# A change to a kernel

A Trainium2 kernel in raw Bass. Each change is traced through the code before it is run; then its result is given, and at the end why.

## The inputs

From the reference program:

~~~python
D_MODEL = 1024
BATCH = 1
SEQ = 256
DEPTH = 2
GRID_W = 64
CTX_LEN = 256
HEAD_DIM = 64
MLA_HEADS = D_MODEL // (2 * HEAD_DIM)
MLA_Q_RANK = 3 * D_MODEL // 8
MLA_KV_RANK = D_MODEL // 4
MLA_NOPE = HEAD_DIM
MLA_ROPE = HEAD_DIM // 2
MLA_QK = MLA_NOPE + MLA_ROPE
MLA_V = HEAD_DIM
NA_HEADS = D_MODEL // (2 * HEAD_DIM)
NA_WIN_ROWS = 8
NA_WIN_COLS = 16
D_IN = MLA_Q_RANK + MLA_KV_RANK + MLA_ROPE + 3 * NA_HEADS * HEAD_DIM
ROPE_THETA = 10000.0
Q_BLOCK = 128
CONV_WIDTH = 31
PEER_HEADS = 8
PEER_N_KEYS = 128
PEER_N_EXPERTS = PEER_N_KEYS * PEER_N_KEYS
PEER_TOPK = 16
PEER_KEY_DIM = 256
PEER_TOKEN_BLOCK = 128
EPS = 1e-6
CHUNK = 64
RMS_EPS = 1e-6
D_FF = 2816
DA_HEADS = 4
DA_HEAD_DIM = 64
DA_V_DIM = 2 * DA_HEAD_DIM
DA_WIDTH = DA_HEADS * DA_V_DIM
ML_HEADS = 4
ML_QK_DIM = 64
ML_V_DIM = 128
ML_WIDTH = ML_HEADS * ML_V_DIM
ML_CONV = 4
ML_QK_COLS = 2 * ML_HEADS * ML_QK_DIM
MIX_WIDTH = DA_WIDTH + ML_WIDTH
SPLIT_IDX = tuple(int(s) for s in np.cumsum(COLS)[:-1])
def setup_inputs(seed=0):
    out = dict(first_inputs(seed))
    for name, value in second_inputs(seed + 1).items():
        if name != "x":
            out[name + "_2"] = value
    return out
def setup_inputs(seed=0):
    import zlib
    import numpy as np
    out = dict(_drawn_inputs(seed))
    spreads = {}
    factors = {'g_norm1': 2.741,
     'mla_g_qa': 8.0,
     'mla_g_kva': 4.627,
     'mla_g_q': 8.0,
     'mla_g_k': 8.0,
     'na_g_q': 8.0,
     'na_g_k': 8.0,
     'na_rpb': 6.724,
     'conv_b_pw1': 18.234,
     'conv_b_ln': 8.297,
     'ml_conv_b_2': 7.95,
     'g_norm2': 3.027,
     'conv_b_dw': 8.0,
     'conv_g_ln': 2.979,
     'conv_b_pw2': 3.104}
    for name, (base, spread) in spreads.items():
        noise = np.random.default_rng([zlib.crc32(name.encode()), seed]).standard_normal(out[name].shape)
        drawn = base * np.exp(spread * noise) if base else spread * noise
        out[name] = jnp.asarray(drawn.astype(out[name].dtype))
    for name, factor in factors.items():
        out[name] = (out[name] * factor).astype(out[name].dtype)
    return out
~~~

## The kernel

This version passes the check below. Parts that the changes do not touch are left out, as marked.

~~~python
import math
from collections import namedtuple
from contextlib import ExitStack
import numpy as np
import concourse.bass as bass
from concourse import mybir
F32 = mybir.dt.float32
F32R = mybir.dt.float32r
U32 = mybir.dt.uint32
ALU = mybir.AluOpType
ACT = mybir.ActivationFunctionType
AX_X = mybir.AxisListType.X
P = 128
D = 1024
KC = D // P
T = 256
# ... lines 17 to 26 left out
FF_TILES = 2816 // P
# ... lines 28 to 37 left out
HALF = D // 2
BANKS = 8
# ... lines 40 to 44 left out
PICKS = H * TB * TOPK
# ... lines 46 to 87 left out
class Plan:
# ... lines 89 to 116 left out
    def products(self, period, times=1, tiles=None):
        uses = self.rotate(self.bank_pos, self.bank_uses, period, times, self.bank_set)
        self.bank_pos += period
        out = []
        for k, u in enumerate(uses):
            if tiles is not None and tiles[k] is not None:
                t = tiles[k]
                out.append(Product(u.unit, u.first, u.per, True, t.unit, t.first, t.per))
            else:
                out.append(Product(u.unit, u.first, u.per, False, u.unit, self.bank_ready[u.unit] + 1 +
                                   sum(o.unit == u.unit and not o.on_tile for o in out if o.bank == u.unit),
                                   0))
        for b in range(BANKS):
            own = [k for k, o in enumerate(out) if o.bank == b and not o.on_tile]
            for k in own:
                out[k] = out[k]._replace(ready_per=len(own))
            self.bank_ready[b] += len(own) * times
        return out
# ... lines 135 to 157 left out
def make_plan():
    plan = Plan()
# ... lines 160 to 162 left out
    def ada_products(part, tiles, banks, turn_bank):
        before, plan.bank_set = plan.bank_set, banks
        rows = plan.products(len(tiles) // 4, 1, tiles[3::4])
        plan.bank_set = [turn_bank]
        out["ada", part] = tiles, rows, plan.product(tiles[-1])
        plan.bank_set = before
# ... lines 169 to 203 left out
    plan.bank_set = ALL_BANKS
    for step in a["order"]:
        a[step] = plan.product()
    plan.bank_set = STREAM_BANKS
# ... lines 208 to 222 left out
        plan.bank_set = PEER_BANKS
# ... lines 224 to 240 left out
        plan.bank_set = STREAM_BANKS
# ... lines 242 to 246 left out
    a["pw1"] = plan.products(4, 2, a["t_pw1"][1::2])
# ... lines 248 to 252 left out
    out["conv"] = a
    out["end", ("conv", 0)] = plan.index
    peer(1)
    def ffn(f):
        a = {"norm": [plan.product() for _ in range(4)]}
# ... lines 258 to 264 stand in the diff
        ffn(2 * l)
        a = {"norm": [plan.product() for _ in range(4)]}
        a["t_z"] = plan.tiles(8, 2)
        a["z"] = plan.products(8, 2, a["t_z"])
        a["t_gate"] = plan.tiles(1)[0]
# ... lines 270 to 274 left out
        plan.bank_set = ALL_BANKS
        for step in a["order"]:
            a[step] = plan.product()
# ... lines 278 to 282 left out
        plan.bank_set = STREAM_BANKS
# ... lines 284 to 289 left out
def bass_two_blocks(nc, stream, x_cols, ctx_cols, cols_in, const_in, tab_attn, tab_mix, rpb_windows, keys_in, gain_rows,
                    experts_u, experts_v, out):
    plan, PL = make_plan()
    exp_scale_m = QK ** -0.5
    exp_scale_n = NOPE ** -0.5
    with ExitStack() as ctx:
        def sb(name, shape, dt=F32):
            return ctx.enter_context(nc.sbuf_tensor(name, shape, dt))
        def sem(name):
            return ctx.enter_context(nc.semaphore(name))
        weights = sb("weights", [P, SLOTS, D])
        h_res = sb("h_res", [P, KC, T])
        sq = sb("sq", [P, KC * T])
# ... lines 303 to 310 stand in the diff
        con = sb("con", [P, NCON])
        mod = sb("mod", [P, LAYERS, 48, 2])
        gain = sb("gain", [P, 5, KC])
        cond = sb("cond", [P, KC, COL_WIDTH])
        mod_rows = sb("mod_rows", [P, 4, HALF])
        rstd = sb("rstd", [P, 2, T])
        small = sb("small", [P, 256])
        arena = sb("arena", [P, T * NKEY])
        ps = ctx.enter_context(nc.psum_tensor("ps", [P, 8, 512], F32))
        h_tok = h_res[:, :, :].rearrange("p c t -> p (c t)").rearrange("p (b n) -> p b n", b=TB)
        x_tok = sq[:, :].rearrange("p (b n) -> p b n", b=TB)
        row_root = sb("row_root", [P, 4, TB])
        stat = sb("stat", [P, 3, 32])
        raw_max, neg_max, row_sum = stat[:, 0], stat[:, 1], stat[:, 2]
        da_stat = small[:, 0:8 * AHEAD].rearrange("p (b n) -> p b n", b=AHEAD)
        def bank(pr):
            return ps[:, pr.bank, :]
# ... lines 328 to 359 left out
        hn_buf = [sq[:, :], A["a2"][:, 0:KC * T]]
# ... lines 361 to 366 left out
        R = carve([("keys", 2 * H * NKEY), ("hb", TB * D), ("q", LEAD * 2 * T), ("s", LEAD * TB * 2 * NKEY),
                   ("s2", TB * 2 * NKEY), ("tv", 64), ("ti", 64), ("tf", 64), ("cand", TB * 256), ("cand2", TB * 256),
                   ("bv", 32), ("bp", 32), ("ab", 128), ("eq", TB * 256), ("res", 64), ("inv", 1), ("idx", PICKS),
                   ("gate", PICKS), ("raw", PICKS), ("act", PICKS), ("w", PICKS), ("diag", DIAGS * P),
                   ("u", U_RING * D), ("v", V_RING * D)])
# ... lines 372 to 387 left out
        expert = R["idx"].bitcast(U32)
        gate, act_raw, act_out, act_w = R["gate"], R["raw"], R["act"], R["w"]
        diag = R["diag"].rearrange("p (r n) -> p r n", r=DIAGS)
        u_ring = R["u"].rearrange("p (r n) -> p r n", r=U_RING)
        v_ring = R["v"].rearrange("p (r n) -> p r n", r=V_RING)
# ... lines 393 to 398 stand in the diff
        acc = V["acc"].rearrange("p (c t) -> p c t", c=KC)
        sig = V["sg"].rearrange("p (b t) -> p b t", b=4)
        pw_tmp = V["tmp"].rearrange("p (b t) -> p b t", b=2)
        M = carve([("z", 16 * T), ("vd", TB * 512), ("vl", TB * 512), ("tab", 6 * T), ("rt", 2 * 2 * T),
                   ("sh", AHEAD * 2 * T), ("pr", AHEAD * 2 * T), ("dif", AHEAD * T), ("pt", 2 * 2 * T), ("y", KC * T),
# ... lines 404 to 428 left out
                 (P, A["kn"], NOPE, "na_g_k")]
        W_BASE, F_BASE = {}, {}
        for f in range(2 * LAYERS):
            F_BASE[f] = FF_TILES * f
            W_BASE["ffn", f] = FF_TILES * f
# ... lines 434 to 441 stand in the diff
        lo_first = sem("lo_first")
        part_used = sem("part_used")
        a_hi_ready = sem("a_hi_ready")
        a_lo_ready = sem("a_lo_ready")
        bank_ready = [sem(f"bank_ready{b}") for b in range(BANKS)]
        bank_taken = [sem(f"bank_taken{b}") for b in range(BANKS)]
# ... lines 448 to 479 left out
        v_landed = [sem(f"v_landed{r}") for r in range(V_RING)]
        dot_done = sem("dot_done")
        gelu_done = sem("gelu_done")
        weighed = sem("weighed")
        diag_ready = sem("diag_ready")
# ... lines 485 to 490 stand in the diff
        tap_done = sem("tap_done")
        centred = sem("centred")
        conv_act = sem("conv_act")
        lam_sum = sem("lam_sum")
# ... lines 495 to 525 left out
        def wait_product(eng, pr, i=0, back=0):
            sems = tile_done if pr.on_tile else bank_ready
            eng.wait_ge(sems[pr.unit], pr.ready_per * i + (pr.ready - back * pr.ready_per))
        def wait_taken(eng, pr, i=0):
            eng.wait_ge(bank_taken[pr.bank], pr.use + pr.per * i)
# ... lines 531 to 536 left out
        def taken(ins, pr):
            ins.then_inc(bank_taken[pr.bank], 1)
# ... lines 539 to 554 left out
        def _(sp):
# ... lines 556 to 563 left out
            while k < len(loads):
                if isinstance(loads[k][0], list):
                    uses, times, first = loads[k]
                    with sp.Fori(0, times) as i:
# ... lines 568 to 583 left out
                if groups > 1:
                    with sp.Fori(0, groups) as i:
# ... lines 586 to 599 left out
        def _(pool):
            def attn():
# ... lines 602 to 607 left out
                for b in range(TB):
# ... lines 609 to 611 left out
                    pool.tensor_tensor(nb[:, b], nb[:, b], mask.to_broadcast([P, T // GRID_W, H, GRID_W]), ALU.add).then_inc(nb_ready, 1)
            def peer(l):
                base = PICKS * l
                for n in range(GROUPS + 1):
                    if n < GROUPS:
                        if n % SPAN == 0:
                            pool.wait_ge(expert_ready, CHOICES * l + n // SPAN + 1)
                        for k in range(SPAN * n, SPAN * (n + 1)):
                            if base + k >= U_RING:
                                pool.wait_ge(dot_done, base + k - U_RING + 1)
# ... lines 622 to 625 left out
                    if n:
                        for k in range(SPAN * (n - 1), SPAN * n):
                            if base + k >= V_RING:
                                pool.wait_ge(v_used, base + k - V_RING + 1)
# ... lines 630 to 639 left out
        def _(act):
# ... lines 641 to 653 left out
            act.activation(cond[:, :, 0], col("c", 0, KC), ACT.Silu).then_inc(cond_ready, 1)
            act.activation(cond[:, :, 1], col("c_ctx", 0, KC), ACT.Silu).then_inc(cond_ready, 1)
# ... lines 656 to 672 left out
            def square_input(src, key):
                act.activation(sq[:, :], src, ACT.Square).then_inc(squares_ready, 1)
# ... lines 675 to 684 left out
            def shift(key, dst, shift_col):
                for c in range(KC):
                    act.wait_ge(scaled_ready, FEEDS[key] - KC + c + 1)
                    act.activation(dst(c), dst(c), ACT.Identity, bias=shift_col(c)).then_inc(a_ready, 1)
            def split_high(key, pl, i, o, used=None):
                t, turn = stream_tile(pl, i, o)
                act.wait_ge(slot_loaded[t.unit], 16 * value(t, turn))
                for half in range(2):
                    if used is not None:
                        used[half]()
                    part = slice(HALF * half, HALF * (half + 1))
                    act.activation(w_hi[:, o % 2, part], weights[:, t.unit, part], ACT.Copy).then_inc(hi_ready, 1)
# ... lines 697 to 717 left out
            def post_rows(s, done, count, halved):
                act.wait_ge(done, count)
# ... lines 720 to 723 left out
            def split_high_input(f, pl, gain_col):
                for c in range(KC):
# ... lines 726 to 729 left out
                    else:
                        act.wait_ge(a_lo_ready, A_BASE["ffn", f] + j + 1)
                    act.activation(a_hi[:, c, :], bank(pr)[:, T * i:T * (i + 1)], ACT.Copy,
                                   scale=gain_col(c)).then_inc(a_hi_ready, 1)
            def start_split(key, pl):
                if PART_BASE[key]:
                    act.wait_ge(part_used, PART_BASE[key])
                split_high(key, pl, 0, 0)
                split_high(key, pl, 0, 1)
            def pre_norm(pr, key):
                act.wait_ge(h_ready, UPDATES[BEFORE[key]])
# ... lines 741 to 745 left out
            def attn():
# ... lines 747 to 755 left out
                act.activation(sq[:, 0:3 * T], A["cq"], ACT.Square).then_inc(latent_sq, 1)
                act.activation(sq[:, 3 * T:3 * T + 2 * S2], A["ckv"], ACT.Square).then_inc(latent_sq, 1)
# ... lines 758 to 764 left out
                for b in range(4):
                    act.activation(vn[:, b, :], ps[:, b, :], ACT.Copy).then_inc(vn_ready, 1)
# ... lines 767 to 803 left out
                def exps(i):
# ... lines 805 to 807 left out
                    if h < H:
                        ins = act.activation(probs[:, i % AHEAD, :], bank(pr), ACT.Exp, scale=exp_scale_m,
                                             bias=neg_max[:, i:i + 1], accum_out=row_sum[:, i:i + 1])
                        taken(ins, pr)
# ... lines 812 to 814 left out
                for what, i in softmax_order(4 * H, 4):
# ... lines 816 to 818 left out
                    elif what == "T":
                        dst = p_turn[i // 2 % 4][:, :, P * (i % 2):P * (i % 2 + 1)]
                        copy_product(pr, dst, bank(pr).rearrange("p (k t) -> p k t", k=4))
                    else:
                        copy_product(pr, oT[:, i, :], bank(pr)[:, 0:T])
            def peer(l):
                pl = PL["peer", l]
                key = f"peer{l}"
                base = PICKS * l
                act.wait_ge(h_ready, UPDATES[BEFORE[key]])
                act.dma_start(R["keys"], keys_in[l]).then_inc(keys_loaded, 16)
                square_input(h_res[:, :, :].rearrange("p c t -> p (c t)"), key)
                if l == 0:
                    ada_copy(2, 0)
                root(pl["norm"], key)
                if l == 0:
                    ada_copy(2, 1)
                shift(key, lambda c: a_in[:, c, :], lambda c: mod[:, l, 24 + c, 0:1])
# ... lines 837 to 848 left out
                def gelu(n):
                    part = slice(SPAN * n, SPAN * (n + 1))
                    act.wait_ge(dot_done, base + SPAN * (n + 1))
                    act.activation(act_out[:, part], act_raw[:, part], ACT.Gelu).then_inc(gelu_done, 1)
                def diagonals(n):
                    act.wait_ge(weighed, GROUPS * l + n + 1)
                    for k in range(SPAN * n, SPAN * (n + 1)):
                        if base + k >= DIAGS:
                            act.wait_ge(v_used, base + k - DIAGS + 1)
                        act.activation(diag[:, k % DIAGS, :], const("ident"), ACT.Copy,
                                       scale=act_w[:, k:k + 1]).then_inc(diag_ready, 1)
                query(0)
                for j, pr in enumerate(pl["rows"]):
                    wait_product(act, pr)
                    ins = act.activation(h_rows[:, j // 2, HALF * (j % 2):HALF * (j % 2 + 1)], bank(pr), ACT.Copy)
                    taken(ins, pr)
# ... lines 865 to 886 left out
                for b in range(TB):
                    act.wait_ge(v_used, base + PICKS - TOPK * (TB - 1 - b))
                    for half in range(2):
                        act.activation(y_rows[:, 2 * b + half, :], ps[:, 2 * b + half, :], ACT.Copy) \
                            .then_inc(y_copied, 1)
            def conv_phase():
# ... lines 893 to 896 left out
                with act.Fori(0, 2) as i:
                    for q, pr in enumerate(pl["pw1"]):
                        wait_product(act, pr, i)
                        act.wait_ge(bank_taken[pr.bank], i * pr.per + (pr.use - 1))
# ... lines 901 to 906 left out
                act.activation(sq[:, :], V["acc"], ACT.Square).then_inc(centred, 1)
                inverse_root(pl["var"], rstd[:, 0, :], D)
                act.preload_act_table(ACT.Silu)
                for c in range(KC):
                    act.wait_ge(centred, 3 + c)
                    act.activation(a_in[:, c, :], acc[:, c, :], ACT.Silu, bias=col("b_ln", c)).then_inc(conv_act, 1)
                act.preload_act_table_set(ROOT_SET)
            def ffn(f):
# ... lines 915 to 918 left out
                    act.dma_start(gains_post, gain_rows).then_inc(gains_loaded, 16)
                start_split(("ffn", f), pl)
                pre_rows(s)
                act.preload_act_table(ACT.Silu)
                split_high_input(f, pl, lambda c: col("gains", 48 * l + 32 * j + c))
# ... lines 924 to 946 stand in the diff
                        step(q, i)
                step(0, 5)
                act.preload_act_table_set(ROOT_SET)
                post_rows(s, part_used, base + PARTS["ffn", f], True)
            def mix(l):
# ... lines 952 to 956 left out
                for j in (0, 2):
                    pr = pl["norm"][j]
                    wait_product(act, pr)
                    for c in (2 * j, 2 * j + 1):
                        ins = act.activation(a_in[:, c, :], bank(pr)[:, T * (c % 2):T * (c % 2 + 1)], ACT.Copy,
# ... lines 962 to 964 left out
                    taken(ins, pr)
                    wait_taken(act, pr)
                    act.sem_inc(a_ready, 1)
                act.wait_ge(lam_sum, l + 1)
                act.activation(small[:, 34:36], small[:, 32:34], ACT.Exp).then_inc(lam_exp, 1)
                with act.Fori(0, 2) as i:
# ... lines 971 to 977 left out
                for b in range(4):
                    dst = vd[:, b, :] if b < 2 else vl[:, b - 2, :]
                    act.activation(dst, ps[:, b, :], ACT.Copy).then_inc(v_mix, 1)
                act.wait_ge(ml_conv, l + 1)
                act.activation(M["cv"], M["cv"], ACT.Silu).then_inc(ml_silu, 1)
# ... lines 983 to 1001 left out
                for h in range(ML_H):
                    pr = pl["spread", h]
                    act.wait_ge(ml_arg_ready, 4 * l + h + 1)
                    taken(act.activation(ml_emn[:, h % 2, :], bank(pr)[:, T:2 * T], ACT.Exp), pr)
# ... lines 1006 to 1013 left out
                act.activation(sq[:, :], M["y"], ACT.Square).then_inc(y_sq, 1)
                for c, pr in enumerate(pl["sub"]):
                    inverse_root(pr, sq[:, 512 * c:512 * (c + 1)], P)
# ... lines 1017 to 1023 left out
        def _(pe):
            def claim(pr, i=0):
                if pr.use > 1:
                    pe.wait_ge(bank_taken[pr.bank], pr.use - 1 + pr.per * i)
            def loaded(t, i=0):
                pe.wait_ge(slot_loaded[t.unit], 16 * value(t, i))
            def finish(ins, pr):
                ins.then_inc(bank_ready[pr.bank], 1)
            def wt(t, k, a=0, b=P):
                return weights[:, t.unit, k * P + a:k * P + b]
            def linear(t, dst, rhs, i=0, start=True, chunks=None, a=0, b=P):
                loaded(t, i)
                for k in range(KC):
                    if chunks is not None:
                        pe.wait_ge(a_ready, chunks - KC + k + 1)
                    ins = pe.matmul(dst, wt(t, k, a, b), rhs(k), start=(k == 0), stop=(k == KC - 1))
                return ins
            def sum_squares(pr, src, n, key=None, rows=P, ones=None):
                claim(pr)
# ... lines 1043 to 1045 left out
                finish(ins, pr)
            def norm(pr, key):
                pe.wait_ge(squares_ready, NORMS[key] + 1)
                sum_squares(pr, lambda k: sq[:, k * T:(k + 1) * T], KC)
            def ada_block(part, q, i=0):
                tiles, rows, _ = PL["ada", part]
                pr = rows[q]
                claim(pr, i)
                for m, t in enumerate(tiles[4 * q:4 * q + 4]):
                    loaded(t, i)
                    for j in range(2):
                        k = 2 * m + j
                        rows = slice(COL_WIDTH * (k % COL_GROUPS), COL_WIDTH * (k % COL_GROUPS + 1))
                        ins = pe.matmul(bank(pr)[rows, :], cond[:, k, :], weights[:, t.unit, HALF * j:HALF * (j + 1)],
                                        start=(k < COL_GROUPS), stop=(k >= KC - COL_GROUPS), skip_group_check=True)
                    ins.then_inc(tile_done[t.unit], 1)
            def ada_turn(part, q, i=0):
                _, rows, turned = PL["ada", part]
                wait_taken(pe, rows[q], i)
                for c in range(4):
                    at = i * (8 * len(rows)) + (8 * q + 2 * c)
                    dst = bank(turned)[:, at:at + 2] if isinstance(at, int) else bank(turned)[:, bass.ds(at, 2)]
# ... lines 1068 to 1095 left out
            def attn():
# ... lines 1097 to 1135 left out
                for j in range(4):
# ... lines 1137 to 1146 left out
                    if j < 3:
                        finish(ins, pr)
                for t in pl["t_kvup"]:
                    loaded(t)
                for h in range(H):
                    pr = pl["kup"][h]
                    claim(pr)
# ... lines 1154 to 1156 left out
                    finish(ins, pr)
                for b in range(4):
                    pr = pl["vm"][b]
                    claim(pr)
# ... lines 1161 to 1166 left out
                    if b < 3:
                        finish(ins, pr)
# ... lines 1169 to 1175 left out
                def rope(products, src):
                    for c, pr in enumerate(products):
                        claim(pr)
                        finish(pe.matmul(bank(pr)[NOPE:QK, :], const("rot_mla", slice(NOPE, QK)), src(c),
# ... lines 1180 to 1188 left out
                claim(PL["ada", 1][2])
# ... lines 1190 to 1204 left out
                for what, i in pl["order"]:
                    pr = pl[what, i]
                    if what == "S":
# ... lines 1208 to 1212 left out
                        claim(pr)
# ... lines 1214 to 1218 left out
                        finish(pe.matmul(bank(pr), q, k, start=True, stop=True), pr)
# ... lines 1220 to 1223 left out
                    else:
                        wait_taken(pe, pl["T", 4 * i + 3])
                        claim(pr)
                        v, hh = (vm, 2 * i) if 2 * i < H else (vn, 2 * i - H)
                        for k in range(4):
                            for e in range(2):
                                ins = pe.matmul(bank(pr)[64 * e:64 * (e + 1), 0:T],
                                                v[:, k, 64 * (hh + e):64 * (hh + e + 1)],
                                                p_turn[(2 * i + e) % 4][:, k, :], start=(k == 0), stop=(k == 3),
                                                skip_group_check=True)
                        finish(ins, pr)
                wait_taken(pe, pl["O", H - 1])
                for m, t in enumerate(pl["t_out"]):
                    pr = pl["out"][m]
                    claim(pr)
                    linear(t, bank(pr)[:, 0:T], lambda k: oT[:, k, :]).then_inc(tile_done[t.unit], 1)
            def zero_y(s):
# ... lines 1241 to 1244 left out
                for b in range(4):
                    pe.matmul(ps[:, b, :], const("zeros"), con[:, 0:HALF], start=True, stop=False,
                              skip_group_check=True)
            def turn_rows(s, products, chunks):
                pe.wait_ge(scaled_first, s + 1)
                pe.wait_ge(scaled_second, s + 1)
                for j, pr in enumerate(products):
                    turn(pr, [(bank(pr)[:, T * i + P * b:T * i + P * (b + 1)],
                               scaled_rows(s)[:, b, P * c:P * (c + 1)], P)
                              for i, c in enumerate(chunks(j)) for b in range(TB)])
            def half_split(half, t, turn, count):
                if half == 0:
# ... lines 1257 to 1263 stand in the diff
                        half_split(k // 4, t, turn, count)
# ... lines 1265 to 1276 stand in the diff
                    half_split(half, t, turn, count)
                    cut = slice(HALF * half, HALF * (half + 1))
                    for tb in range(TB):
                        at = slice(P * tb, P * (tb + 1))
                        for v, w in ((v_hi, w_hi), (v_lo, w_hi), (v_hi, w_lo)):
                            ins = pe.matmul(ps[:, 2 * tb + half, :], v[:, b, at], w[:, o % 2, cut],
                                            start=False, stop=False, skip_group_check=True)
                    ins.then_inc(part_used, 1)
            def peer(l):
                pl = PL["peer", l]
                base = PICKS * l
                if l == 0:
                    claim(PL["ada", 2][2])
# ... lines 1290 to 1296 left out
                def query(h):
                    for t, pr in zip(pl["t_query"][2 * h:2 * h + 2], pl["query"][h]):
                        claim(pr)
                        linear(t, bank(pr)[:, 0:T], lambda k: a_in[:, k, :]).then_inc(tile_done[t.unit], 1)
                def keys(h):
                    pr = pl["keys"][h]
                    claim(pr)
# ... lines 1304 to 1309 left out
                    finish(ins, pr)
                def values(n):
                    b = n % PER_HEAD // SPAN
                    for k in range(SPAN * n, SPAN * (n + 1)):
                        pe.wait_ge(diag_ready, base + k + 1)
                        pe.wait_ge(v_landed[k % V_RING], landed(l, k, V_RING))
                        for half in range(2):
                            ins = pe.matmul(ps[:, 2 * b + half, :], diag[:, k % DIAGS, :],
                                            v_ring[:, k % V_RING, HALF * half:HALF * (half + 1)],
                                            start=(k == TOPK * b), stop=(k == PICKS - 1 - TOPK * (TB - 1 - b)),
                                            skip_group_check=True)
# ... lines 1321 to 1354 left out
            def conv_phase():
# ... lines 1356 to 1358 left out
                with pe.Fori(0, 2) as i:
                    for q, pr in enumerate(pl["pw1"]):
                        claim(pr, i)
# ... lines 1362 to 1365 left out
                claim(PL["ada", 3][2])
# ... lines 1367 to 1370 left out
                sum_squares(pl["var"], lambda k: sq[:, k * T:(k + 1) * T], KC)
                pe.wait_ge(conv_act, KC)
                for m, t in enumerate(pl["t_pw2"]):
                    pr = pl["pw2"][m]
                    claim(pr)
                    linear(t, bank(pr)[:, 0:T], lambda k: a_in[:, k, :]).then_inc(tile_done[t.unit], 1)
            def ffn(f):
                pl = PL["ffn", f]
                s = BLOCKS.index(("ffn", f))
                base = W_BASE["ffn", f]
                if s:
                    zero_y(s)
                turn_rows(s, pl["norm"], lambda j: (j, j + 4))
# ... lines 1384 to 1394 stand in the diff
                first(0, 0, A_BASE["ffn", f])
                if s == 0:
                    zero_y(s)
                with pe.Fori(0, 5) as i:
                    for q in range(4):
# ... lines 1400 to 1404 left out
            def mix(l):
# ... lines 1406 to 1408 left out
                with pe.Fori(0, 2) as i:
                    for t, pr in zip(pl["t_z"], pl["z"]):
                        claim(pr, i)
                        linear(t, bank(pr)[:, 0:T], lambda k: a_in[:, k, :], i).then_inc(tile_done[t.unit], 1)
                t, pr = pl["t_gate"], pl["gate"]
                claim(pr)
# ... lines 1415 to 1418 left out
                for tiles, y0 in ((pl["t_vd"], 0), (pl["t_vl"], 2)):
                    for m, t in enumerate(tiles):
                        loaded(t)
                        for j in range(2):
                            k = 2 * m + j
                            for b in range(TB):
                                ins = pe.matmul(ps[:, y0 + b, :], a_in[:, k, P * b:P * (b + 1)],
                                                weights[:, t.unit, 512 * j:512 * (j + 1)],
                                                start=(k == 0), stop=(k == KC - 1), skip_group_check=True)
                        ins.then_inc(tile_done[t.unit], 1)
                wait_taken(pe, pl["z"][7], 1)
                for c, pr in enumerate(pl["rope"]):
                    claim(pr)
                    finish(pe.matmul(bank(pr), const("rot_da"), z[:, 2 * c:2 * c + 2, :], start=True, stop=True), pr)
                pe.wait_ge(da_roped, l + 1)
                pe.wait_ge(v_mix, 4 * (l + 1))
                for what, i in pl["order"]:
                    pr = pl[what, i]
                    if what == "S":
                        h, qb = i // 2, i % 2
                        claim(pr)
# ... lines 1440 to 1446 left out
                        finish(ins, pr)
# ... lines 1448 to 1451 left out
                    else:
                        wait_taken(pe, pl["T", 2 * i + 1])
                        claim(pr)
# ... lines 1455 to 1457 left out
                        finish(ins, pr)
# ... lines 1459 to 1463 left out
                for h in range(ML_H):
                    pr = pl["spread", h]
                    claim(pr)
                    finish(pe.matmul(bank(pr), const("sel", slice(0, ML_H), P * h, P * (h + 1)),
# ... lines 1468 to 1470 left out
                    claim(pr)
# ... lines 1472 to 1474 left out
                    finish(ins, pr)
                    wait_taken(pe, pr)
                    pr = pl["num", h]
                    claim(pr)
# ... lines 1479 to 1484 left out
                    finish(ins, pr)
                pe.wait_ge(y_sq, l + 1)
                for c, pr in enumerate(pl["sub"]):
                    sum_squares(pr, lambda k, c=c: sq[:, 512 * c:512 * (c + 1)], 1)
                pe.wait_ge(y_ready, l + 1)
                for k, t in enumerate(pl["t_out"]):
                    loaded(t)
                    for b in range(TB):
                        for half in range(2):
                            ins = pe.matmul(ps[:, 2 * b + half, :], y_t[:, k, P * b:P * (b + 1)],
                                            weights[:, t.unit, HALF * half:HALF * (half + 1)],
                                            start=(k == 0), stop=(k == KC - 1), skip_group_check=True)
# ... lines 1497 to 1502 left out
        def _(dve):
# ... lines 1504 to 1537 left out
            def split_low(key, pl, i, o):
                t, _ = stream_tile(pl, i, o)
                period = len(pl["t_body"])
                for half in range(2):
                    dve.wait_ge(hi_ready, i * (2 * period) + (2 * (SPLIT_BASE[key] + o) + half + 1))
# ... lines 1543 to 1546 left out
            def split_low_input(key, pl, gain_col):
                for c in range(KC):
                    i, j = c // 4, c % 4
                    pr = pl["norm"][j]
                    dve.wait_ge(a_hi_ready, A_BASE[key] + c + 1)
# ... lines 1552 to 1556 left out
                    else:
                        taken(ins, pr)
                        wait_taken(dve, pr)
                        dve.sem_inc(a_lo_ready, 1)
# ... lines 1561 to 1569 left out
            def post_rows(s):
# ... lines 1571 to 1576 left out
                for b in range(TB):
                    link(dve.scalar_tensor_tensor(out=x_tok[:, b, :], in0=y_tok(b), scalar=row_root[:, 3, b:b + 1],
                                                  in1=gains_post[:, s, :], op0=ALU.mult, op1=ALU.mult))
                    dve.tensor_tensor(h_tok[:, b, :], h_tok[:, b, :], x_tok[:, b, :], ALU.add).then_inc(rows_added, 1)
# ... lines 1581 to 1585 left out
            def attn():
# ... lines 1587 to 1671 left out
                dve.sem_inc(h_ready, 1)
            def peer(l):
                pl = PL["peer", l]
                base = PICKS * l
# ... lines 1676 to 1692 left out
                def choose(c):
# ... lines 1694 to 1717 left out
                    dve.scalar_tensor_tensor(out=expert[:, TOPK * c:TOPK * (c + 1)], in0=pick[:, 0, b],
                                             scalar=float(NKEY), in1=pick[:, 1, b], op0=ALU.mult,
                                             op1=ALU.add).then_inc(expert_ready, 1)
# ... lines 1721 to 1752 left out
                for j, pr in enumerate(pl["back"]):
                    wait_product(dve, pr)
                    for i in range(2):
                        c = 2 * j + i
                        ins = dve.scalar_tensor_tensor(out=h_res[:, c, :], in0=bank(pr)[:, T * i:T * (i + 1)],
                                                       scalar=mod[:, l, 40 + c, 0:1], in1=h_res[:, c, :],
                                                       op0=ALU.mult, op1=ALU.add)
                    taken(ins, pr)
                if l < LAYERS - 1:
                    wait_taken(dve, pl["back"][3])
                    dve.sem_inc(h_ready, 1)
            def conv_phase():
# ... lines 1765 to 1770 left out
                with dve.Fori(0, 2) as i:
                    for q, pr in enumerate(pl["pw1"]):
                        dve.wait_ge(sig_ready, i * 4 + (q + 1))
                        taken(dve.scalar_tensor_tensor(
                            out=padded[:, bass.ds(i * 4 + q, 1), half:half + T].rearrange("p c t -> p (c t)"),
                            in0=bank(pr)[:, 0:T], scalar=cols[:, bass.ds(i * 4 + (COL["b_pw1"][0] + q), 1)],
                            in1=sig[:, q, :], op0=ALU.add, op1=ALU.mult), pr)
                    wait_taken(dve, pl["pw1"][3], i)
                    n = 0
                    for j in range(TAPS):
                        for q in range(4):
# ... lines 1782 to 1784 left out
                            if j == 0:
                                ins = dve.tensor_scalar(a, x, w, cols[:, bass.ds(i * 4 + (COL["b_dw"][0] + q), 1)],
                                                        ALU.mult, ALU.add)
                            else:
                                dve.wait_ge(tap_done, i * (4 * TAPS) + (n - 3))
                                ins = dve.scalar_tensor_tensor(out=a, in0=x, scalar=w, in1=a, op0=ALU.mult, op1=ALU.add)
# ... lines 1791 to 1793 left out
                dve.sem_inc(conv_ready, 1)
                pr = pl["mean"]
                wait_product(dve, pr)
                taken(dve.scalar_tensor_tensor(out=acc, in0=bank(pr)[:, 0:T].unsqueeze(1).to_broadcast([P, KC, T]),
                                               scalar=-1.0 / D, in1=acc, op0=ALU.mult, op1=ALU.add), pr)
                wait_taken(dve, pr)
                dve.sem_inc(centred, 1)
# ... lines 1801 to 1805 left out
                for m, pr in enumerate(pl["pw2"]):
                    wait_product(dve, pr)
                    tmp = pw_tmp[:, m % 2, :]
                    taken(dve.tensor_scalar(tmp, bank(pr)[:, 0:T], col("b_pw2", m), mod[:, 1, 16 + m, 0:1], ALU.add,
                                            ALU.mult), pr)
                    wait_taken(dve, pr)
                    link(dve.tensor_tensor(h_res[:, m, :], h_res[:, m, :], tmp, ALU.add))
                dve.sem_inc(h_ready, 1)
            def ffn(f):
                pl = PL["ffn", f]
                l, j = f // 2, f % 2
                split_low(("ffn", f), pl, 0, 0)
                split_low(("ffn", f), pl, 0, 1)
                s = BLOCKS.index(("ffn", f))
# ... lines 1820 to 1845 stand in the diff
                step(0, 5)
                post_rows(s)
            def mix(l):
                pl = PL["mix", l]
                lam_init = 0.8 - 0.6 * math.exp(-0.3 * l)
                place = BLOCKS.index(("mix", l))
                pre_rows(place)
                for j in (1, 3):
# ... lines 1854 to 1860 left out
                    taken(ins, pr)
                    wait_taken(dve, pr)
                    dve.sem_inc(a_ready, 1)
# ... lines 1864 to 1869 left out
                dve.scalar_tensor_tensor(out=small[:, 37:38], in0=small[:, 35:36], scalar=-lam_init,
                                         in1=small[:, 34:35], op0=ALU.add, op1=ALU.subtract)
# ... lines 1872 to 1876 left out
                dve.tensor_scalar(g(0), bank(pr)[rows, 0:T], col("b_i", l, rows=rows), None, ALU.add)
                taken(dve.tensor_scalar(g(1), bank(pr)[rows, T:2 * T], col("b_f", l, rows=rows), None, ALU.add), pr)
# ... lines 1879 to 1884 left out
                dve.tensor_scalar(g(2), g(2), 1.0, None, ALU.add).then_inc(gate_e1, 1)
                dve.wait_ge(gate_ln, l + 1)
                link(dve.tensor_tensor(g(4), g(4), g(3), ALU.subtract))
                link(dve.tensor_tensor_scan(g(3), g(5), g(4), 0.0, ALU.mult, ALU.add))
# ... lines 1889 to 1894 left out
                for c, pr in enumerate(pl["rope"]):
# ... lines 1896 to 1898 left out
                    taken(dve.tensor_tensor(tmp, bank(pr).rearrange("p (c t) -> p c t", c=2),
# ... lines 1900 to 1902 left out
                    ins = dve.tensor_tensor(x, x, tmp, ALU.add)
                ins.then_inc(da_roped, 1)
                for c in range(4):
                    ins = dve.tensor_scalar(conv[:, c, :], z[:, 8 + c, :], col("ml_w", 16 * l + 4 * c + 3),
                                            col("ml_b", 4 * l + c), ALU.mult, ALU.add)
                link(ins)
                for d in range(1, ML_TAPS):
                    for c in range(4):
                        ins = dve.scalar_tensor_tensor(out=conv[:, c, d:T], in0=z[:, 8 + c, 0:T - d],
                                                       scalar=col("ml_w", 16 * l + 4 * c + 3 - d),
                                                       in1=conv[:, c, d:T], op0=ALU.mult, op1=ALU.add)
# ... lines 1914 to 1916 left out
                def row_max(i):
# ... lines 1918 to 1920 left out
                    taken(dve.scalar_tensor_tensor(out=s, in0=bank(pr).rearrange("p (c t) -> p c t", c=2),
                                                   scalar=exp_scale_n,
                                                   in1=da_mask[:, i % TB:i % TB + 1, :].to_broadcast([P, 2, T]),
                                                   op0=ALU.mult, op1=ALU.add), pr)
# ... lines 1925 to 1928 left out
                def difference(i):
# ... lines 1930 to 1934 left out
                    dve.scalar_tensor_tensor(out=da_dif[:, i % AHEAD, :], in0=da_pr[:, i % AHEAD, 1, :], scalar=st[:, 6:7],
                                             in1=da_dif[:, i % AHEAD, :], op0=ALU.mult, op1=ALU.add) \
# ... lines 1937 to 1943 left out
                for h in range(ML_H):
                    pr = pl["spread", h]
                    wait_product(dve, pr)
                    dve.tensor_tensor(ml_arg[:, h % 2], bank(pr)[:, 0:T].unsqueeze(1).to_broadcast([P, TB, T]),
                                      causal, ALU.add).then_inc(ml_arg_ready, 1)
# ... lines 1949 to 1951 left out
                    taken(dve.scalar_tensor_tensor(out=ml_w[:, h % 2], in0=bank(pr).rearrange("p (s t) -> p s t", s=TB),
# ... lines 1953 to 1961 left out
                    taken(dve.tensor_tensor(y_t[:, DA_H + h, :], bank(pr)[:, 0:T], den, ALU.mult), pr)
# ... lines 1963 to 1979 left out
    part = w[:, P * m:P * (m + 1)]
# ... lines 1981 to 2019 left out
        part, first, end = ADA_PARTS[2]
# ... lines 2021 to 2139 left out
    plan, _ = make_plan()
# ... lines 2141 to 2171 left out
~~~

## The check

Each version is built for the chip and then run in the instruction-level simulator with its race detector on. The run must end, and the outputs must be finite and agree with the reference within bounds. A version can fail by a data race, a semaphore race, a deadlock, NaN or inf, wrong values, a read of memory that it has not written, or a refusal by the build. The simulator fills memory that was never written with NaN and refuses most reads of bytes that still belong to an earlier tile.

## Change 1, to the kernel above

~~~diff
--- before.py
+++ after.py
@@ -258,7 +258,7 @@
         a["t_first"] = plan.tiles(2)
         a["t_body"] = plan.tiles(12, 5)
         plan.tiles(4)
-        a["gu"] = plan.products(2, 11)
+        a["gu"] = plan.products(4, 11)
         out["ffn", f] = a
         out["end", ("ffn", f)] = plan.index
     for l in range(LAYERS):
@@ -303,8 +303,8 @@
         a_in = sq[:, :].rearrange("p (c t) -> p c t", c=KC)
         w_hi = sb("w_hi", [P, 2, D], F32R)
         w_lo = sb("w_lo", [P, 2, D], F32R)
-        a_hi = sb("a_hi", [P, KC, T], F32R)
-        a_lo = sb("a_lo", [P, KC, T], F32R)
+        a_pair = sb("a_pair", [P, KC, 2, T], F32R)
+        a_hi, a_lo = a_pair[:, :, 0, :], a_pair[:, :, 1, :]
         v_hi = sb("v_hi", [P, 2, T], F32R)
         v_lo = sb("v_lo", [P, 2, T], F32R)
         cols = sb("cols", [P, NCOL])
@@ -393,6 +393,8 @@
         y_rows = sq[:, :].rearrange("p (b n) -> p b n", b=2 * TB)
         act_ring = sq[:, 0:2 * T].rearrange("p (b t) -> p b t", b=2)
         v_full = sq[:, 2 * T:4 * T].rearrange("p (b t) -> p b t", b=2)
+        up_ring = sq[:, 4 * T:6 * T].rearrange("p (b t) -> p b t", b=2)
+        low_ring = sq[:, 6 * T:8 * T].rearrange("p (b t) -> p b t", b=2)
         PAD = T + TAPS - 1
         V = carve([("pad", KC * PAD), ("acc", KC * T), ("sg", 4 * T), ("tmp", 2 * T)])
         padded = V["pad"].rearrange("p (c t) -> p c t", c=KC)
@@ -434,8 +436,8 @@
         SPLIT_BASE, PART_BASE, A_BASE = {}, {}, {}
         for f in range(2 * LAYERS):
             key = ("ffn", f)
-            SPLIT_BASE[key], PART_BASE[key], A_BASE[key] = 3 * FF_TILES * f, 5 * FF_TILES * f, KC * f
-        PARTS = {key: 5 * FF_TILES for key in PART_BASE}
+            SPLIT_BASE[key], PART_BASE[key], A_BASE[key] = 3 * FF_TILES * f, 4 * FF_TILES * f, KC * f
+        PARTS = {key: 4 * FF_TILES for key in PART_BASE}
         slot_loaded = [sem(f"slot_loaded{s}") for s in range(SLOTS)]
         tile_done = [sem(f"tile_done{s}") for s in range(SLOTS)]
         hi_ready = sem("hi_ready")
@@ -485,6 +487,10 @@
         v_used = sem("v_used")
         y_copied = sem("y_copied")
         act_ready = sem("act_ready")
+        gate_summed = sem("gate_summed")
+        v_made = sem("v_made")
+        low_copied = sem("low_copied")
+        low_added = sem("low_added")
         w_ready = sem("w_ready")
         sig_ready = sem("sig_ready")
         conv_ready = sem("conv_ready")
@@ -924,23 +930,31 @@
                 gu = pl["gu"]
                 base = PART_BASE["ffn", f]
                 def silu(q, i):
-                    pr = gu[q % 2]
-                    wait_product(act, pr, i * 2 + q // 2)
-                    act.activation(act_ring[:, q % 2, :], bank(pr)[:, 0:T], ACT.Silu).then_inc(act_ready, 1)
+                    act.wait_ge(gate_summed, i * 4 + (F_BASE[f] + q + 1))
+                    act.activation(act_ring[:, q % 2, :], act_ring[:, q % 2, :], ACT.Silu).then_inc(act_ready, 1)
                 def part(i, n):
-                    return lambda: act.wait_ge(part_used, i * 20 + (base + n))
+                    return lambda: act.wait_ge(part_used, i * 16 + (base + n))
+                def whole(q, i, e):
+                    return lambda: wait_product(act, gu[2 * (q % 2) + e], i * 2 + q // 2)
+                def copy_low(q, i, e):
+                    pr = gu[2 * (q % 2) + e]
+                    if F_BASE[f] + q:
+                        act.wait_ge(low_added, i * 8 + (2 * (F_BASE[f] + q) + e - 1))
+                    act.activation(low_ring[:, e, :], bank(pr)[:, T:2 * T], ACT.Copy).then_inc(low_copied, 1)
                 def step(q, i):
-                    n = 5 * (q + 1)
-                    pr = gu[(q + 1) % 2]
-                    split_high(("ffn", f), pl, i, 3 * q + 4, (part(i, n - 1), part(i, n)))
-                    split_high(("ffn", f), pl, i, 3 * q + 5,
-                               (part(i, n + 1), lambda: wait_product(act, pr, i * 2 + (q + 1) // 2)))
+                    n = 4 * q + 3
+                    split_high(("ffn", f), pl, i, 3 * q + 4, (part(i, n), whole(q + 1, i, 0)))
+                    copy_low(q + 1, i, 0)
+                    split_high(("ffn", f), pl, i, 3 * q + 5, (part(i, n + 1), whole(q + 1, i, 1)))
+                    copy_low(q + 1, i, 1)
                     silu(q + 1, i)
                     if isinstance(i, int):
                         return
                     split_high(("ffn", f), pl, i, 3 * q + 6, (part(i, n + 2), part(i, n + 3)))
-                split_high(("ffn", f), pl, 0, 2, (part(0, 1), part(0, 2)))
-                split_high(("ffn", f), pl, 0, 3, (part(0, 3), lambda: wait_product(act, gu[0])))
+                split_high(("ffn", f), pl, 0, 2, (part(0, 1), whole(0, 0, 0)))
+                copy_low(0, 0, 0)
+                split_high(("ffn", f), pl, 0, 3, (part(0, 2), whole(0, 0, 1)))
+                copy_low(0, 0, 1)
                 silu(0, 0)
                 with act.Fori(0, 5) as i:
                     for q in range(4):
@@ -1257,7 +1271,7 @@
                     pe.wait_ge(lo_first, count)
                 else:
                     pe.wait_ge(tile_done[t.unit], value(t, turn))
-            def first_matrix(pl, i, o, count, dst, chunks=None):
+            def first_matrix(pl, i, o, count, pr, chunks=None):
                 t, turn = stream_tile(pl, i, o)
                 for k in range(KC):
                     if k % 4 == 0:
@@ -1265,12 +1279,13 @@
                     if chunks is not None:
                         pe.wait_ge(a_lo_ready, chunks + k + 1)
                     cut = slice(k * P, (k + 1) * P)
-                    pe.matmul(dst, w_hi[:, o % 2, cut], a_hi[:, k, :], start=(k == 0), stop=False)
-                    pe.matmul(dst, w_hi[:, o % 2, cut], a_lo[:, k, :], start=False, stop=False)
-                    ins = pe.matmul(dst, w_lo[:, o % 2, cut], a_hi[:, k, :], start=False, stop=(k == KC - 1))
+                    pe.matmul(bank(pr), w_hi[:, o % 2, cut], a_pair[:, k].rearrange("p e t -> p (e t)"),
+                              start=(k == 0), stop=False, skip_group_check=True)
+                    ins = pe.matmul(bank(pr)[:, 0:T], w_lo[:, o % 2, cut], a_hi[:, k, :], start=False,
+                                    stop=(k == KC - 1), skip_group_check=True)
                     if k == 3:
                         ins.then_inc(part_used, 1)
-                return ins
+                finish(ins, pr)
             def second_matrix(pl, i, o, count, b):
                 t, turn = stream_tile(pl, i, o)
                 for half in range(2):
@@ -1384,11 +1399,11 @@
                 gu = pl["gu"]
                 split = SPLIT_BASE["ffn", f]
                 def first(q, i, chunks=None):
-                    pr = gu[q % 2]
                     o = 3 * q - 1 if q else 0
-                    claim(pr, i * 2 + q // 2)
-                    first_matrix(pl, i, o, i * 12 + (split + o + 1), bank(pr)[:, 0:T], chunks).then_inc(part_used, 1)
-                    finish(first_matrix(pl, i, o + 1, i * 12 + (split + o + 2), bank(pr)[:, T:2 * T]), pr)
+                    for e in range(2):
+                        pr = gu[2 * (q % 2) + e]
+                        claim(pr, i * 2 + q // 2)
+                        first_matrix(pl, i, o + e, i * 12 + (split + o + e + 1), pr, chunks if e == 0 else None)
                 def second(q, i, o):
                     pe.wait_ge(w_ready, i * 4 + (base + q + 1))
                     second_matrix(pl, i, o, i * 12 + (split + o + 1), q % 2)
@@ -1820,26 +1835,41 @@
                 pre_rows(s)
                 split_low_input(("ffn", f), pl, lambda c: col("gains", 48 * l + 32 * j + c))
                 gu = pl["gu"]
+                def both_sum(q, i, e, out):
+                    pr = gu[2 * (q % 2) + e]
+                    dve.wait_ge(low_copied, i * 8 + (2 * (F_BASE[f] + q) + e + 1))
+                    dve.tensor_tensor(out[:, q % 2, :], bank(pr)[:, 0:T], low_ring[:, e, :], ALU.add) \
+                        .then_inc(low_added, 1)
+                    dve.wait_ge(low_added, i * 8 + (2 * (F_BASE[f] + q) + e + 1))
+                    dve.sem_inc(bank_taken[pr.bank], 1)
+                def gate_sum(q, i):
+                    both_sum(q, i, 0, act_ring)
+                    dve.sem_inc(gate_summed, 1)
                 def gated(q, i):
-                    pr = gu[q % 2]
-                    j = i * 2 + q // 2
+                    both_sum(q, i, 1, up_ring)
                     dve.wait_ge(act_ready, i * 4 + (F_BASE[f] + q + 1))
-                    a, up = act_ring[:, q % 2, :], bank(pr)[:, T:2 * T]
+                    a, up = act_ring[:, q % 2, :], up_ring[:, q % 2, :]
                     dve.tensor_tensor(v_full[:, q % 2, :], a, up, ALU.mult)
-                    taken(dve.tensor_tensor(v_hi[:, q % 2, :], a, up, ALU.mult), pr)
-                    wait_taken(dve, pr, j)
+                    dve.tensor_tensor(v_hi[:, q % 2, :], a, up, ALU.mult).then_inc(v_made, 1)
+                    dve.wait_ge(v_made, i * 4 + (F_BASE[f] + q + 1))
                     dve.tensor_tensor(v_lo[:, q % 2, :], v_full[:, q % 2, :], v_hi[:, q % 2, :].bitcast(F32),
                                       ALU.subtract).then_inc(w_ready, 1)
                 def step(q, i):
                     split_low(("ffn", f), pl, i, 3 * q + 4)
+                    gate_sum(q + 1, i)
                     split_low(("ffn", f), pl, i, 3 * q + 5)
                     gated(q + 1, i)
                     if isinstance(i, int):
                         return
                     split_low(("ffn", f), pl, i, 3 * q + 6)
                 split_low(("ffn", f), pl, 0, 2)
+                gate_sum(0, 0)
                 split_low(("ffn", f), pl, 0, 3)
                 gated(0, 0)
+                with dve.Fori(0, 5) as i:
+                    for q in range(4):
+                        step(q, i)
+                step(0, 5)
                 with dve.Fori(0, 5) as i:
                     for q in range(4):
                         step(q, i)
~~~

### Trace

1. The hunks in order.
- Plan: `a["gu"]` goes from 2 to 4 products, 11 times.
- `a_hi` and `a_lo` become the two halves of one tensor, `a_pair` [P, KC, 2, T].
- `up_ring` (4T..6T) and `low_ring` (6T..8T) are new views in `sq`.
- `PART_BASE` and `PARTS` go from 5 to 4 per `FF_TILES`.
- Four semaphores are added: `gate_summed`, `v_made`, `low_copied`, `low_added`.
- ACT: `silu` works in place on `act_ring`; `copy_low` is new; the waits of `split_high` are renumbered.
- PE: `first_matrix` writes a whole bank with N = 512, and adds w_lo·a_hi into the low half.
- PE: `first` uses one bank per matrix.
- DVE: `both_sum`, `gate_sum` and a new `gated`. A `with dve.Fori(0, 5)` loop and a `step(0, 5)` are added after `gated(0, 0)`.

2. Plan counts. FF_TILES = 2816 // 128 = 22, so q_global runs 0..21, with i = 0..4 of four steps and a tail. Product 2*(q%2)+e is turn i*2+q//2. The last trip is i = 5 with step(0): q = 1, turn 10, which is the eleventh. So `products(4, 11)` matches.

3. `part_used`. The old `first` gave 3 increments per pair: k == 3 twice and one end. The new one gives 2, at k == 3 of each matrix, with the ends carried by `finish` on `bank_ready`. `second_matrix` gives 2. The total is 4 per q, 16 per trip and 88 per ffn, which agrees with `4 * FF_TILES` and `i * 16`. For step q = 0, n = 3: `part(i, 3)` is reached by the k == 3 increment of q+1's first matrix (2 from first(0), then 1), after which `whole(1, i, 0)` frees the second half. Then `part(i, 4)` and `whole(1, i, 1)` do the same for the second matrix. These are consistent.

4. PE numerics. The bank's first matmul, `start=(k == 0)`, covers 512 columns, one 2 KiB bank; the third product accumulates into columns 0:T. By the Trainium skill's PSUM page, the start clears bits over the bank, and nothing restarts inside the group. Columns T:2T hold w_hi·a_lo, and `both_sum` adds it. The maths is complete.

5. Could `low_ring` be overwritten before it is read? `copy_low(q, i, e)` waits for `low_added` >= 2(F+q)+e-1, counting indices up to 2q+e-2, which is the previous user of slot e. That closes. It reads the bank after `whole` waited on `bank_ready`. DVE reads the same bank only after `low_copied`, and the bank is released only after `low_added` >= its own index, so ACT and DVE do not collide there.

6. Is the in-place `silu` ordered? `gate_sum` waits on its own `low_added`, then increments `gate_summed`; ACT waits F+q+1; `gated` waits `act_ready`. The next write to that ring slot is by DVE, after that. `v_full` and `v_hi` are followed by a wait on `v_made`, F+q+1. One pass over q = 0..21 is sound.

7. New regions of `sq`. They overlap the buffer used by the norm, whose transposes run on PE before `first(0)`. The first `low_ring` write follows `bank_ready` from PE's first matrix, later in PE program order, so those reads are done.

8. Now the DVE loop. After the hunk the printed order is: `gated(0, 0)`; the added `with dve.Fori(0, 5) as i: for q in range(4): step(q, i)`; the added `step(0, 5)`; then the unchanged context `with dve.Fori(0, 5) as i:` with its body, `step(0, 5)` and `post_rows(s)`. Is one of the two loops removed? The hunk has no `-` line for either, and the header's 26 to 41 lines agree with a loop kept plus a loop added. DVE therefore runs q = 1..21 twice. ACT and PE have one loop each.

9. Does any wait stop the second pass? Trip i = 0, q = 0 begins with `split_low(..., 0, 4)`, waiting for `hi_ready` >= 2*(SPLIT_BASE+4)+half+1, i.e. 9 and 10 for f = 0. By then `hi_ready` is 132 (66 tiles × 2), since tile index 65 was already split. It passes at once. `gate_sum(1, 0)` waits `low_copied` >= 3, while it stands at 44; it passes. `gated` waits `act_ready` >= 2, standing at 22; it passes. `low_added` and `v_made` pass too. No wait holds the repeat, so no hang appears here.

10. What does it touch unordered? The first pass ends with `split_low` of i = 5, o = 4 and 5 (tiles 64 and 65) and `gated(1, 5)`, which gives the last `w_ready`. PE can start `second_matrix` for tile 65 only after `w_ready` 22, and reads `w_lo[:, 1]`, `v_hi` and `v_lo`. Immediately afterwards DVE's repeat runs `split_low(0, 4)`, into the w_lo half o % 2 = 0, then `gate_sum(1, 0)`, then `split_low(0, 5)` into half 1, then `gated(1, 0)`, which rewrites `v_hi[:, 1]` and `v_lo[:, 1]`. PE reads exactly these slots for tile 65. The `part_used` waits that protect `w_lo` reach DVE through `hi_ready`, which is already exhausted. `gated`'s protection likewise came from fresh ACT signals. Nothing orders the PE reads against the DVE writes. The operand lines of `split_low` are left out, but `gated` is printed and suffices.

11. Further damage. `act_ring`, `up_ring` and v_full in `sq` are rewritten while ACT may enter `post_rows` after `part_used` 88. `bank_taken` gets 42 extra increments in ffn 0, and `w_ready` 21 extra, so later waits and claims pass early. Values would also be wrong. These come after or beside the race of step 10.

12. Forecast. The single-pass protocol holds, but the repeated DVE loop passes all its waits and overwrites `v_hi`, `v_lo` and the `w_lo` halves while PE finishes. On every schedule the accesses are unordered, so a data race detected in the first ffn ranks first. Early semaphore values for the next ffn and wrong numbers rank behind it.

Verdict before the run: it fails with a data race (chance of passing: 3 in 100).

### Result

The version failed with a data race.

~~~text
RaceCondition: Single-core race (core 0)
READ(weights) without proper synchronization with prior op WRITE(weights) that updates slot_loaded3 to 1008, but this READ only waited on slot_loaded3 >= 992. The prior op is SDMA packets on HWDGE queue of SP (qSPDynamicHW) engines 0,1,2,3,4,5,6,7,8,9,10,11,12,13,14,15 (#252 on engine 0).
Prior Instruction I-97 :  SP DMACopy out=[dt.float32@weights_set+3072:[[4096, 128], [1, 1024]], R64[SP_bcreg0_lo:SP_bcreg0_hi]] in=[dt.float32@stream_set:R[SP_tmp_95][[1024, 128], [1, 1024]], R64[SP_bcreg0_lo:SP_bcreg0_hi]] queue=qSPDynamicHW mode=Copy oob_is_err=True cce_op=AluOpType.bypass single_packet=False ant_dge_precooked=True  update:S[slot_loaded3]+=16
Current Instruction I-20300 : DVE TensorTensor wait:S[hi_ready]>=R[DVE_tmp_20297] out=[dt.float32r@w_lo_set:[[2048, 128], [1, 512]]] in=[dt.float32@weights_set+3072:[[4096, 128], [1, 512]], dt.float32@w_hi_set:[[2048, 128], [1, 512]]] op=AluOpType.subtract  update:S[lo_first]++1
~~~

## Trying a fix

Steps 8 and 9 found it: the repeated DVE loop. I-20300 is `split_low` rereading `weights` slot 3 behind an already satisfied `hi_ready`. It therefore inherits only `slot_loaded3` >= 992, while SP's DMA I-97 refills that slot, updating to 1008.

~~~diff
--- before.py
+++ after.py
@@ -1871,8 +1871,4 @@
                         step(q, i)
                 step(0, 5)
-                with dve.Fori(0, 5) as i:
-                    for q in range(4):
-                        step(q, i)
-                step(0, 5)
                 post_rows(s)
             def mix(l):
~~~

One loop and one tail remain, so DVE handles q = 0..21 once, with 44 `low_added` and 22 `w_ready` increments matching ACT and PE. Each `split_low` again follows a fresh `hi_ready`, after ACT's slot wait. The 4-per-step `part_used` counts and ring reuse recount correctly. The remaining risk is a left-out user of the changed banks or `sq` regions, or a second fault that the early race hid. Chance of passing: 90 in 100.

The patched version passed the check.

The run confirms that with one DVE loop and one tail the version passes; the patched version was not run on a chip. The patch cures the fault: it adds no wait and gives up no part of the change or overlap. The cause states as fact that the flagged read is a repeated one. The message does not name the copy, but the pass with the first copy kept bears this out. No other printed loop needs the same mend.

## Why change 1 failed

The rule is the message's: a read of a weight slot must be ordered after the load that fills it. The Trainium skill's DMA page agrees that only the full count means the data landed.

Before the change, a single pass carried that order through `hi_ready`. ACT's `split_high` waits on `slot_loaded[t.unit]` before its increments, and DVE's read follows them. A count already met carries no later load.

A chip would be harmed too: the overview page calls unsynchronised access a real hazard.

The trace in hindsight. Step 8 decided it, with step 9: two DVE loops, and no printed wait that holds the second.

Step 10 picked other pairs, PE's reads against DVE's writes of `w_lo`, `v_hi` and `v_lo`. The pair reported is SP's load of a `weights` slot against DVE's read of it. Step 10's pairs follow from the missing order, but no run reported them.

Step 9's passage through `split_low` and step 10's `w_lo` operands rested in part on left-out lines. The message supplies the operands and the `lo_first` increment.

Step 11's surplus, 42 on `bank_taken` and 21 on `w_ready`, is absent from the patched version. Its pass also supports the single-pass protocol of steps 2 to 7 in the simulator.

To carry over. When a change rewrites code just before a loop whose waits are cumulative counts, check that the loop appears once on that engine. A second copy with the same counts finds every one already met, so those waits order neither its reads nor its writes with what the other engines and the loads do later.
